# A change to a kernel

A Trainium2 kernel in Tile. Each change is traced through the code before it is run; then its result is given, and at the end why.

## The inputs

From the reference program:

~~~python
D_MODEL = 1024
BATCH = 1
SEQ = 256
DEPTH = 2
GRID_W = 64
CTX_LEN = 256
N_BRANCHES = 3
HG_HEADS = 4
HG_DK = 128
HG_DV = 128
HG_KDIM = HG_HEADS * HG_DK
HG_WIDTH = HG_HEADS * HG_DV
HG_CHUNK = 64
ATT_HEADS = 8
ATT_KV_HEADS = 2
HEAD_DIM = 64
ATT_GROUP = ATT_HEADS // ATT_KV_HEADS
ATT_WIDTH = ATT_HEADS * HEAD_DIM
ATT_KV_WIDTH = ATT_KV_HEADS * HEAD_DIM
ROPE_THETA = 10000.0
ROPE_PAIRS_AXIS = HEAD_DIM // 4
Q_BLOCK = 128
LRU_WIDTH = 512
LRU_BLOCKS = 8
LRU_BLOCK_W = LRU_WIDTH // LRU_BLOCKS
CONV_W = 4
RG_C = 8.0
D_FF = 2816
N_EXPERTS = 8
TOP_K = 2
EPS = 1e-6
IN_SIZES = (HG_KDIM, HG_KDIM, HG_KDIM, HG_WIDTH, HG_WIDTH,
            ATT_WIDTH, ATT_KV_WIDTH, ATT_KV_WIDTH,
            LRU_WIDTH, LRU_WIDTH,
            N_BRANCHES * D_MODEL)
IN_DIM = sum(IN_SIZES)
F32 = jnp.float32
kernel_name = 'hybrid_hgrn2_gqa_rglru_moe_dit'
~~~

The reference program's inputs, by name, type and shape:

~~~text
x: float32 [1, 256, 1024]
c: float32 [1, 1024]
ctx: float32 [1, 256, 1024]
c_ctx: float32 [1024]
ada_w: float32 [2, 1024, 6144]
ada_b: float32 [2, 6144]
mix_norm_w: float32 [2, 1024]
ffn_norm_w: float32 [2, 1024]
w_in: float32 [2, 1024, 7424]
hg_lb_logits: float32 [2, 2, 512]
hg_norm_w: float32 [2, 512]
q_norm_w: float32 [2, 64]
k_norm_w: float32 [2, 64]
lru_conv_w: float32 [2, 4, 512]
lru_conv_b: float32 [2, 512]
lru_wa: float32 [2, 2, 8, 64, 64]
lru_ba: float32 [2, 2, 512]
lru_wx: float32 [2, 2, 8, 64, 64]
lru_bx: float32 [2, 2, 512]
lru_lambda: float32 [2, 2, 512]
w_br_a: float32 [2, 512, 1024]
w_br_b: float32 [2, 512, 1024]
w_br_c: float32 [2, 512, 1024]
w_out: float32 [2, 1024, 1024]
ffn_w_gate: float32 [1, 1024, 2816]
ffn_w_up: float32 [1, 1024, 2816]
ffn_w_down: float32 [1, 2816, 1024]
router_w: float32 [1, 1024, 8]
moe_w_gate: float32 [1, 8, 1024, 2816]
moe_w_up: float32 [1, 8, 1024, 2816]
moe_w_down: float32 [1, 8, 2816, 1024]
final_norm_w: float32 [1024]
~~~

## The kernel

This version passes the check below. Parts that the changes do not touch are left out, as marked.

~~~python
import contextlib
import math
from contextlib import ExitStack
import numpy as np
import concourse.bass as bass
import concourse.tile as tile
from concourse import mybir
from concourse._compat import with_exitstack
F32 = mybir.dt.float32
F32R = mybir.dt.float32r
I32 = mybir.dt.int32
AF = mybir.ActivationFunctionType
ALU = mybir.AluOpType
AX = mybir.AxisListType
PSUM = bass.MemoryType.PSUM
P = 128
KD = 8
NE = 8
FT = 22
EPS = 1e-6
ACT_SETS = {AF.Exp: 6, AF.Ln: 6, AF.Sigmoid: 2, AF.Tanh: 2, AF.Silu: 18}
V_ADAB, V_MIX, V_FFN, V_FIN = 0, 96, 112, 128
V_LB, V_HGW, V_QN, V_KN = 136, 152, 160, 162
V_CW, V_CB, V_BA, V_BX, V_LAM = 164, 196, 204, 220, 236
NVEC = 252
C_ID, C_BD, C_ROT, C_COS, C_SIN = 0, 128, 256, 384, 640
C_IOTA = 896
NCST = 1024
C_I64, C_RNK, C_CAP, C_TRI, C_LT8 = (NCST + o for o in (0, 128, 192, 256, 384))
NCSM = NCST + 448
RANKS = (0, 4, 1, 5, 2, 6, 3, 7)
CAPS = (128, 64, 128, 64, 128, 64, 128, 64)
LEVELS = (0, 1, 2, 4, 8, 16)
def host_constants():
# ... lines 35 to 55 left out
    c[:, C_CAP:C_CAP + 64] = np.tile(np.array(CAPS), 8)[None]
# ... lines 57 to 67 left out
def host_layout(x, c, ctx, c_ctx, ada_w, ada_b, mix_norm_w, ffn_norm_w, w_in, hg_lb_logits, hg_norm_w,
# ... lines 69 to 71 left out
    def tiles(w, kt, cols):
        k, n = w.shape
        return w.reshape(k // (kt * P), kt, P, n // cols, cols).transpose(3, 0, 2, 1, 4).reshape(-1, P, kt * cols)
    def chan(v, n):
        return v.reshape(-1, n, P).transpose(2, 0, 1).reshape(P, -1)
    out = {}
    xs = np.concatenate([ctx[0], x[0]], axis=0)
# ... lines 79 to 87 left out
    qperm = np.concatenate([np.concatenate([heads[j], heads[4 + j]]) for j in range(4)])
    def cols(kind, h):
        if kind == "qg":
            return np.concatenate([128 * h + np.arange(128), 2048 + 128 * h + np.arange(128)])
        if kind == "f":
            return np.concatenate([512 + 128 * h + np.arange(128), 1024 + 128 * h + np.arange(128)])
        if kind == "bq":
            return 2560 + qperm[256 * h:256 * h + 256]
        base = {"v": 1536, "kv": 3072, "cx": 3328, "cg": 3840, "ma": 4352, "mb": 5376, "mc": 6400}[kind]
        return base + 256 * h + np.arange(256)
# ... lines 98 to 104 left out
    moe = np.empty((NE, 33, P, 2048), np.float32)
# ... lines 106 to 140 left out
W_IN_ORDER = [
# ... lines 142 to 145 left out
    [("cx", 0), ("cx", 1), ("v", 0), ("qg", 0), ("v", 1), ("f", 0), ("kv", 0), ("qg", 1), ("cg", 0),
     ("cg", 1), ("bq", 0), ("qg", 2), ("f", 1), ("mc", 0), ("mc", 1), ("mc", 2), ("bq", 1), ("mc", 3),
     ("qg", 3), ("f", 3), ("mb", 0), ("f", 2), ("mb", 1), ("mb", 2), ("mb", 3), ("ma", 0), ("ma", 1),
     ("ma", 2), ("ma", 3)],
]
PLAN = {
    "moe": (4, 1),
    "ps": (3, 3, 1, 1),
    "ffn": (4, 0),
    "mix": ((0, 0), (0, 1)),
    "fa": 11,
    "pre": 4,
    "hold": 5,
    "ff": (1, 1),
    "sg": 1,
    "tt": 2,
    "td": 2,
    "slots": (3, 5, 8),
    "pk": 3,
    "gd": 1,
    "sd": 8,
    "dv": ([], [4, 5, 6, 7, 8, 9, 10, 11, 12, 13, 14, 15, 16, 17, 18]),
    "al": 2,
    "pc": ((), ()),
# ... lines 170 to 173 left out
def tile_kernel(ctx: ExitStack, tc: tile.TileContext, xT, cT, cR, ada_w, w_in, w_br, w_out, ffn_gu, ffn_d, router,
                moe, lru_bd, vec, cst, lmask, outT, dbg=None):
    nc = tc.nc
    V, S, G, T = nc.vector, nc.scalar, nc.gpsimd, nc.tensor
    def dump(name, ap):
        if dbg is not None and name in dbg:
            nc.gpsimd.dma_start(dbg[name], ap)
    const = ctx.enter_context(tc.tile_pool(name="const", bufs=1))
    wpool = ctx.enter_context(tc.tile_pool(name="wpool", bufs=3))
    hpool = ctx.enter_context(tc.tile_pool(name="hpool", bufs=1))
    adp = ctx.enter_context(tc.tile_pool(name="adp", bufs=2))
    xpool = ctx.enter_context(tc.tile_pool(name="xpool", bufs=8))
    tpool = ctx.enter_context(tc.tile_pool(name="tpool", bufs=2))
    psum = ctx.enter_context(tc.tile_pool(name="psum", bufs=1, space=PSUM))
    cnt = [0]
    def nm(s):
        cnt[0] += 1
        return f"{s}_{cnt[0]}"
    def pt(tag, bufs, shape=(P, 512)):
        return psum.tile(list(shape), F32, tag=tag, name=nm(tag), bufs=bufs)
    n_pj, n_pm, n_po, n_pa = PLAN["ps"]
    def pj(shape=(P, 512)):
        return pt("pj", n_pj, shape)
    def pm(shape=(P, 512)):
        return pt("pm", n_pm, shape)
    def pa():
        return pt("pa", n_pa) if n_pa else pm()
    cs_in = const.tile([P, KD, 2], F32, name="cs_in")
    nc.sync.dma_start(cs_in, cT)
    vv = const.tile([P, NVEC], F32, name="vv")
    nc.sync.dma_start(vv, vec)
    xts = []
    for k in range(KD):
        x_t = xpool.tile([P, 512], F32, tag="xm", name=nm("x"))
# ... lines 208 to 210 left out
    cc = const.tile([P, NCST], F32, name="cc")
    lm = const.tile([P, 2, len(LEVELS), 32], I32, name="lm")
    ident = cc[:, C_ID:C_ID + P]
# ... lines 214 to 217 left out
    iota = cc[:, C_IOTA:C_IOTA + P]
    def vcol(off):
        return vv[:, off:off + 1]
    epsc = const.tile([P, 1], F32, name="epsc")
    V.memset(epsc, EPS)
    oned = const.tile([P, P], F32, name="oned")
    V.memset(oned, 1.0 / 1024.0)
    onev = const.tile([P, P], F32, name="onev")
    V.memset(onev, 1.0 / 128.0)
    def sigmoid(out, in_, bias=0.0):
        S.activation(out, in_, AF.Sigmoid, bias=bias)
    csil = const.tile([P, KD, 32], F32, name="csil")
    G.memset(csil, 0.0)
    sg = const.tile([P, KD, 2], F32, name="sg")
    sigmoid(sg, cs_in)
    V.tensor_tensor(csil[:, :, 0:2], sg, cs_in, ALU.mult)
    s8 = const.tile([P, 16], F32, name="s8")
    s8n = const.tile([P, 16], F32, name="s8n")
    lam = vv[:, V_LAM:V_LAM + 16]
    tl = tpool.tile([P, 16], F32, tag="rstd", name="tl")
    S.activation(tl, lam, AF.Abs)
    S.activation(tl, tl, AF.Exp, scale=-1.0)
    lw = tpool.tile([P, 3, 16], F32, tag="tmp", name="lw")
# ... lines 241 to 248 left out
    V.tensor_tensor(tl, tl, lw[:, 0], ALU.mult)
    V.scalar_tensor_tensor(tl, lam, 0.0, tl, ALU.min, ALU.subtract)
    V.tensor_scalar(s8, tl, 8.0, None, ALU.mult)
    V.tensor_scalar(s8n, tl, -8.0, None, ALU.mult)
    s8d = const.tile([P, 16], F32, name="s8d")
    V.tensor_scalar(s8d, tl, 16.0, None, ALU.mult)
    tiny = const.tile([P, 1], F32, name="tiny")
    V.memset(tiny, 1e-37)
    lb = const.tile([P, 4, 8], F32, name="lb")
    l0, l1 = vv[:, V_LB:V_LB + 8], vv[:, V_LB + 8:V_LB + 16]
    V.tensor_tensor(lb[:, 0], l0, l1, ALU.max)
    V.tensor_tensor(lb[:, 1], l0, lb[:, 0], ALU.subtract)
    V.tensor_tensor(lb[:, 2], l1, lb[:, 0], ALU.subtract)
    S.activation(lb[:, 1:3], lb[:, 1:3], AF.Exp)
    V.tensor_tensor(lb[:, 0], lb[:, 1], lb[:, 2], ALU.add)
    V.reciprocal(lb[:, 3], lb[:, 0])
    V.tensor_tensor(lb[:, 1], lb[:, 1], lb[:, 3], ALU.mult)
    V.tensor_tensor(lb[:, 2], lb[:, 2], lb[:, 3], ALU.mult)
    V.tensor_tensor(lb[:, 2], lb[:, 1], lb[:, 2], ALU.add)
    V.tensor_tensor(lb[:, 2], lb[:, 2], lb[:, 1], ALU.subtract)
    V.tensor_scalar(lb[:, 3], lb[:, 2], -1.0, 1.0, ALU.mult, ALU.add)
    lb_v, lb_n = lb[:, 2], lb[:, 3]
    more = {"pool": None, "raw": 0, "sp": 0, "own": []}
    turn = {"raw": 0, "sp": 0}
    def more_buffers(pool, n_raw, n_split):
        more.update(pool=pool, raw=n_raw, sp=n_split)
    def take(kind, base):
        turn[kind] += 1
        own = more["own"] if kind == "raw" else []
        return wpool if turn[kind] % (base + more[kind] + len(own)) < base else more["pool"]
    def load(ap, n=2048):
        if more["own"]:
            j = turn["raw"] % (3 + more["raw"] + len(more["own"]))
            if j in PLAN["slots"]:
                turn["raw"] += 1
                r = more["own"][PLAN["slots"].index(j)]
                nc.sync.dma_start(r[:, :n], ap)
                return r
        p = take("raw", 3)
        r = p.tile([P, 2048], F32, tag="raw", name=nm("raw"), bufs=3 if p is wpool else more["raw"])
        nc.sync.dma_start(r[:, :n], ap)
        return r
    def split(src, shape):
        p = take("sp", 2)
        n = 2 if p is wpool else more["sp"]
        hi = p.tile([P] + list(shape), F32R, tag="whi", name=nm("whi"), bufs=n)
        lo = p.tile([P] + list(shape), F32R, tag="wlo", name=nm("wlo"), bufs=n)
        with tc.high_priority():
            S.activation(hi, src, AF.Copy)
            V.tensor_tensor(lo, src, hi.bitcast(F32), ALU.subtract)
        return hi, lo
    def mm3(ps, w, h, n, first=True, last=True):
        (whi, wlo), (hhi, hlo) = w, h
        for k in range(n):
            T.matmul(ps, whi(k), hhi(k), start=first and k == 0, stop=False)
            T.matmul(ps, whi(k), hlo(k), start=False, stop=False)
            T.matmul(ps, wlo(k), hhi(k), start=False, stop=last and k == n - 1)
    def pair_fn(hi, lo, f):
        return (lambda k: f(hi, k)), (lambda k: f(lo, k))
    mods = [const.tile([P, 48, 2], F32, name=f"mods{i}") for i in range(2)]
    coefs = [[const.tile([P, KD, 2], F32, name=f"coef{i}{n}") for n in range(2)] for i in range(2)]
    def ada(i, n, raw=None):
        if raw is None:
            raw = load(ada_w[i, n])
        raw = raw.rearrange("p (k c) -> p k c", k=KD)
        ps = pm()
        for k in range(KD):
            g = k % 4
            T.matmul(ps[32 * g:32 * g + 32, :256], csil[:, k, :], raw[:, k], start=k < 4, stop=k >= 4,
                     tile_position=(0, 32 * g))
        a = tpool.tile([P, 256], F32, tag="ada", name=nm("ada"), bufs=2)
        V.tensor_copy(a, ps[:, :256])
        return lambda: ada_end(i, n, a)
    def ada_rows(i, n, rows_c, scratch):
        raw = load(ada_w[i, n]).rearrange("p (q k) -> p q k", q=2)
        o = adp.tile([P, 2, 2], F32, tag="o", name=nm("o"))
        for q in range(2):
            for r in range(2):
                V.scalar_tensor_tensor(scratch if r == 0 else raw[:, q], raw[:, q], 1.0, rows_c[:, r], ALU.mult,
                                       ALU.mult, accum_out=o[:, q, r:r + 1])
        ada_bias(i, n, o)
    def ada_end(i, n, a):
        pp = pm((P, 2, P))
        for q in range(2):
            T.transpose(pp[:, q], a[:, q * P:(q + 1) * P], ident)
        o = mods[i][:, 2 * n:2 * n + 2]
        V.tensor_reduce(o, pp.rearrange("p q (g r) -> p q r g", r=32)[:, :, 0:2], AX.X, ALU.add)
        ada_bias(i, n, o)
    def ada_bias(i, n, src):
        o = mods[i][:, 2 * n:2 * n + 2]
        bias = vv[:, V_ADAB + 48 * i + 2 * n:V_ADAB + 48 * i + 2 * n + 2, None]
        V.tensor_tensor(o, src, bias.to_broadcast([P, 2, 2]), ALU.add)
        for w, off, n0 in ((0, V_MIX + 8 * i, 4), (1, V_FFN + 8 * i, 16)):
            if n0 <= n < n0 + 4:
                q = 2 * (n - n0)
                V.scalar_tensor_tensor(coefs[i][w][:, q:q + 2], o, 1.0,
                                       vv[:, off + q:off + q + 2, None].to_broadcast([P, 2, 2]), ALU.add, ALU.mult)
    pending, early, ends, on_rows = [], [], [], []
    def filler(n=1):
        for _ in range(n):
            if pending and pending[0][1] in PLAN["dv"][pending[0][0]]:
                ada_rows(*pending.pop(0), *on_rows)
            elif pending:
                ends.append(ada(*pending.pop(0)))
                if len(ends) > 1:
                    ends.pop(0)()
    def flush():
        while ends:
            ends.pop(0)()
    def rstd_of(ps, n):
        r = tpool.tile([P, 512], F32, tag="rstd", name=nm("rstd"))
        S.activation(r[:, :n], ps[:, :n], AF.Ln, bias=epsc)
        S.activation(r[:, :n], r[:, :n], AF.Exp, scale=-0.5)
        return r
    class Norm:
        def __init__(self, n, direct=None, rows=False):
            self.n, self.k, self.direct, self.rows = n, 0, direct, rows
            if direct:
                return
            self.acc = tpool.tile([P, 512], F32, tag="rstd", name=nm("acc"))[:, :n]
        def add(self, x):
            n = self.n
            if self.direct:
                sq = tpool.tile([P, 512], F32, tag="tmp", name=nm("sq"))[:, :n]
# ... lines 373 to 381 left out
            if self.k:
                sq = tpool.tile([P, 512], F32, tag="tmp", name=nm("sq"))[:, :n]
# ... lines 384 to 399 left out
    def modulate(tiles, norm, a, sh, scratch=None):
        hi = hpool.tile([P, KD, 512], F32R, tag="hhi", name=nm("hhi"))
        lo = hpool.tile([P, KD, 512], F32R, tag="hlo", name=nm("hlo"))
# ... lines 403 to 414 left out
    BOTH = ((0, 0, 256, 1), (256, 256, 256, 0))
    def mixers(i, h, mp, new_merged):
        hhi, hlo = h
# ... lines 418 to 420 left out
        def wk(tag, bufs=1, shape=(P, 512), dt=F32):
            bufs = PLAN["b"][i].get(tag, bufs)
            return mp.tile(list(shape), dt, tag=tag, name=nm(tag), bufs=bufs)
        def project(raw, j, t0):
            w = split(raw.rearrange("p (k c) -> p k c", k=KD)[:, :, j * P:(j + 1) * P], (KD, P))
            ps = pj()
            mm3(ps[:, :512 - t0], pair_fn(*w, lambda t, k: t[:, k]),
                pair_fn(hhi, hlo, lambda t, k: t[:, k, t0:512]), KD)
            return ps
        def put_y(y, j, src):
            hi, lo = wk("yhi", 6, (P, n_o), F32R), wk("ylo", 6, (P, n_o), F32R)
            S.activation(hi, src, AF.Copy)
            V.tensor_tensor(lo, src, hi.bitcast(F32), ALU.subtract)
            y[0][j], y[1][j] = hi, lo
# ... lines 435 to 437 left out
        def silu_of(ps, tag, bufs):
            o = wk(tag, bufs, (P, n_o))
            e = tpool.tile([P, 512], F32, tag="tmp", name=nm("si"))
            with tc.high_priority():
                S.activation(o, ps[:, :n_o], AF.Copy)
            sigmoid(e[:, :n_o], o)
            V.tensor_tensor(o, o, e[:, :n_o], ALU.mult)
            return o
        def natural(ps, tag, bufs):
            vt = tpool.tile([P, 512], F32, tag="tmp", name=nm("vt"))
            with tc.high_priority():
                S.activation(vt, ps, AF.Copy)
            pp = pm((P, 4, P))
            for c in range(4):
                T.transpose(pp[:, c], vt[:, c * P:(c + 1) * P], ident)
            o = wk(tag, bufs, (P, 4, P))
            V.tensor_copy(o, pp)
            return o
# ... lines 456 to 471 left out
        def hgrn_pre(d, hd, fps):
            f, kk = wk("h_f", 3), wk("h_k", 3)
            with tc.high_priority():
                S.activation(f, fps, AF.Sigmoid)
                S.activation(kk, fps, AF.Sigmoid, scale=-1.0)
            if i == 1:
                c = 4 * d + hd
                V.tensor_scalar(f, f, lb_n[:, c:c + 1], lb_v[:, c:c + 1], ALU.mult, ALU.add)
                V.tensor_scalar(kk, kk, lb_n[:, c:c + 1], None, ALU.mult)
            return f, kk
        def hgrn_main(d, hd, f, kk, o):
            q, vn = q_sb[hd], v_nat[hd]
            order = (0, 1, 2, 3) if d == 0 else (1, 0, 3, 2)
# ... lines 485 to 494 left out
            def compact(l, b):
                if pcs[l // nb] is None:
                    pcs[l // nb] = pm((P, nb, n_c, 32))
                ps = pcs[l // nb]
                for c in range(n_c):
                    for j in range(4):
                        t0 = c * P + 32 * j
                        T.matmul(ps[32 * j:32 * j + 32, l % nb, c, :], ko[:, t0:t0 + 32], b[:, t0:t0 + 32],
                                 start=True, stop=True, tile_position=(0, 32 * j))
                V.copy_predicated(sc, lm[:, d, l, None, :].to_broadcast([P, n_c, 32]), ps[:, l % nb])
# ... lines 505 to 554 left out
        def hgrn_finish(hd, o):
            o = o[:, :n_o]
            sq = wk("h_o", 1, (P, n_o))
            S.activation(sq, o, AF.Square)
            ps = pm()
            T.matmul(ps[:, :n_o], onev, sq, start=True, stop=True)
            r = rstd_of(ps, n_o)[:, :n_o]
            V.scalar_tensor_tensor(sq, o, vcol(V_HGW + 4 * i + hd), r, ALU.mult, ALU.mult)
            V.tensor_tensor(sq, sq, g_sb[hd], ALU.mult)
            put_y(ya, hd, sq)
        def lru(j, xps):
# ... lines 566 to 580 left out
            for d in range(2):
# ... lines 582 to 588 left out
                u = xpool.tile([P, 512], F32, tag="xm", name=nm("u")) if i == 0 else wk("l_u", 6)
# ... lines 590 to 613 left out
        def lru_gate(j, gps):
            g, t = wk("l_g", 4)[:, :n_o], wk("l_a", 2)[:, :n_o]
            with tc.high_priority():
                S.activation(g, gps[:, :n_o], AF.Copy)
            S.activation(t, g, AF.Square)
            V.tensor_scalar(t, t, 0.044715, 1.0, ALU.mult, ALU.add)
            V.tensor_tensor(t, t, g, ALU.mult)
            S.activation(t, t, AF.Sigmoid, scale=2.0 * math.sqrt(2.0 / math.pi))
            V.tensor_tensor(t, t, g, ALU.mult)
            V.tensor_tensor(t, t, hs[j][:, first:], ALU.mult)
            put_y(yc, j, t)
# ... lines 625 to 639 left out
        rows = [slice(64 * hh, 64 * hh + 64) for hh in range(2)]
        def stack(src, hh, hi, lo):
            S.activation(hi, src[rows[hh]], AF.Copy)
            V.tensor_tensor(lo, src[rows[hh]], hi.bitcast(F32), ALU.subtract)
        def keys(kps):
            kf = wk("h_k", 3)
            head_norm(kps, 0, vcol(V_KN + i), kf)
            kv_sb["k"] = []
            for hh in range(2):
                hi, lo, here, there = wk("a_kh", 2, dt=F32R), wk("a_kl", 2, dt=F32R), rows[hh], rows[1 - hh]
                stack(kf, hh, hi[here], lo[here])
                S.activation(hi[there], kf[here], AF.Copy)
                S.activation(lo[there], lo[here].bitcast(F32), AF.Copy)
                kv_sb["k"].append((hi, lo))
# ... lines 654 to 663 left out
            def scores(tq, hh):
                n, ps = P * (2 if tq < 2 else 4), pm()
                (hi, lo), qh = kv_sb["k"][hh], q[hh][:, (tq - c0) * P:(tq - c0 + 1) * P]
                T.matmul(ps[:, :n], qh, hi[:, :n], start=True, stop=False)
                T.matmul(ps[:, :n], qh, lo[:, :n], start=False, stop=True)
                pss.append(ps)
# ... lines 670 to 713 left out
        for n, (kind, half) in enumerate(W_IN_ORDER[i]):
# ... lines 715 to 757 left out
        mhi = hpool.tile([P, KD, 512], F32R, tag="hhi", name=nm("mhi"))
        mlo = hpool.tile([P, KD, 512], F32R, tag="hlo", name=nm("mlo"))
# ... lines 760 to 763 left out
    def add_residual(dst, ps, i, gj, m, halves):
        for (s0, d0, w, c) in halves:
            V.scalar_tensor_tensor(dst[:, s0:s0 + w], ps[:, d0:d0 + w], mods[i][:, gj + m, c:c + 1],
                                   dst[:, s0:s0 + w], ALU.mult, ALU.add)
    def out_proj(i, mh, xt, n, halves, norm, each=None):
        for c in range(4):
            raw = load(w_out[i, c])
# ... lines 771 to 784 left out
    norm = Norm(512)
# ... lines 786 to 790 left out
    for k, tg in ((0, "hlo"), (2, "hhi")):
        raw = hpool.tile([P, 2, 2048], F32, tag=tg, name=nm("ada0"))
# ... lines 793 to 809 left out
    with tc.tile_pool(name="mix0", bufs=1) as mp:
        more_buffers(mp, *PLAN["mix"][0])
        mh = mixers(0, h, mp, lambda: xpool.tile([P, 512], F32, tag="xm", name=nm("mg")))
        more_buffers(None, 0, 0)
    xts = []
    for k in range(KD):
        x_t = xpool.tile([P, 512], F32, tag="xm", name=nm("x"))
        S.dma_start(x_t, xT[:, k, :])
        xts.append(x_t)
    norm = out_proj(0, mh, xts, 512, BOTH, Norm(512))
# ... lines 820 to 825 left out
    with tc.tile_pool(name="ffn", bufs=1) as fp:
        more_buffers(fp, *PLAN["ffn"])
        def act():
            return fp.tile([P, 512], F32, tag="act", name=nm("act"), bufs=3)
        rows_c, scratch = (fp.tile([P] + s_, F32, tag=tg, name=tg) for tg, s_ in (("rc", [2, 1024]), ("scr", [1024])))
# ... lines 831 to 834 left out
        norm = Norm(512)
        for hf in range(2):
            ahi, alo = [], []
            for t in range(11 * hf, 11 * hf + 11):
# ... lines 839 to 850 left out
                ahi.append(fp.tile([P, 512], F32R, tag="ahi", name=nm("ahi"), bufs=PLAN["fa"]))
                alo.append(fp.tile([P, 512], F32R, tag="alo", name=nm("alo"), bufs=PLAN["fa"]))
# ... lines 853 to 872 left out
    with tc.tile_pool(name="mix1", bufs=1) as mp:
        more_buffers(mp, *PLAN["mix"][1])
        h = modulate(xts, norm, coefs[1][0], mods[1][:, 0:8],
                     lambda: mp.tile([P, 512], F32, tag="h_f", name=nm("mt"), bufs=PLAN["b"][1].get("h_f", 3)))
# ... lines 877 to 883 left out
    mo = ctx.enter_context(tc.tile_pool(name="moe", bufs=1))
    filler(len(pending))
    flush()
    LAT = ((256, 0, 256, 0),)
    xl = [t[:, 256:] for t in xts]
    a2, sh2 = coefs[1][1], mods[1][:, 24:32]
    def mt(shape, tag, bufs=1, dt=F32):
        return mo.tile([P] + list(shape), dt, tag=tag, name=nm(tag), bufs=bufs)
    iota64 = cm[:, :P]
    tri, lt8 = cm[:, C_TRI - NCST:C_LT8 - NCST], cm[:, C_LT8 - NCST:NCSM - NCST]
    rnk, cap = (cm[:, o - NCST:o - NCST + 64].rearrange("p (s e) -> p s e", e=NE) for o in (C_RNK, C_CAP))
    eid = iota[:, None, :NE].to_broadcast([P, NE, NE])
    rta, rts, rtc = mt((KD, NE), "rta"), mt((KD, NE), "rts"), mt((NE,), "rtc")
    V.tensor_tensor(rta, rt, a2[:, :, 0:1].to_broadcast([P, KD, NE]), ALU.mult)
    V.tensor_tensor(rts, rt, sh2[:, :, 0:1].to_broadcast([P, KD, NE]), ALU.mult)
    pc = pm((P, KD, NE))
    T.matmul(pc, onev, rts, start=True, stop=True)
    V.tensor_reduce(rtc, pc.rearrange("p k e -> p e k"), AX.X, ALU.add)
    V.tensor_scalar(rtc, rtc, 128.0, None, ALU.mult)
    pl = pt("po", 1, (P, 2, NE))
    pqs = [pm((P, 4, P)) for _ in range(4)]
    def rows_of(m):
        for t in range(2):
            T.matmul(pl[:, t], xl[m][:, t * P:(t + 1) * P], rta[:, m], start=m + t == 0, stop=m == KD - 1,
                     skip_group_check=True)
            T.transpose(pqs[2 * t + m // 4][:, m % 4], xl[m][:, t * P:(t + 1) * P], ident)
    S.activation(mt((1,), "most"), epsc, AF.Exp)
    norm = out_proj(1, mh, xts, 256, LAT, Norm(256, rows=True), rows_of)
    for k in range(KD):
        dump(f"x3_{k}", xts[k])
    with tc.high_priority():
        lg = mt((2, NE), "lg")
        for t in range(2):
            V.scalar_tensor_tensor(lg[:, t], pl[:, t], norm.r[:, t:t + 1], rtc, ALU.mult, ALU.add)
        gt, eq = mt((2, NE, NE), "gt"), mt((2, NE, NE), "eq")
        lj, le = lg[:, :, None, :].to_broadcast([P, 2, NE, NE]), lg[:, :, :, None].to_broadcast([P, 2, NE, NE])
        V.tensor_tensor(gt, lj, le, ALU.is_gt)
        V.tensor_tensor(eq, lj, le, ALU.is_equal)
        V.tensor_tensor(eq, eq, lt8.rearrange("p (e j) -> p e j", j=NE)[:, None].to_broadcast([P, 2, NE, NE]), ALU.mult)
        V.tensor_tensor(gt, gt, eq, ALU.add)
        sel, wgt, pos = mt((2, NE), "sel"), mt((2, NE), "wgt"), mt((2, NE), "pos")
        V.tensor_reduce(sel, gt, AX.X, ALU.add)
        V.tensor_scalar(sel, sel, 1.5, None, ALU.is_lt)
        mx = mt((4, 2), "mx")
        V.tensor_reduce(mx[:, 0], lg, AX.X, ALU.max)
        V.tensor_tensor(wgt, lg, mx[:, 0, :, None].to_broadcast([P, 2, NE]), ALU.subtract)
        S.activation(wgt, wgt, AF.Exp)
        V.tensor_tensor(wgt, wgt, sel, ALU.mult)
        V.tensor_reduce(mx[:, 1], wgt, AX.X, ALU.add)
        V.reciprocal(mx[:, 2], mx[:, 1])
        V.tensor_tensor(wgt, wgt, mx[:, 2, :, None].to_broadcast([P, 2, NE]), ALU.mult)
        pp = pm((P, 3, NE))
        T.matmul(pp[:, 0:2], tri, sel, start=True, stop=False)
        T.matmul(pp[:, 1], onev, sel[:, 0], start=False, stop=True)
        V.tensor_scalar(pos, pp[:, 0:2], 128.0, None, ALU.mult)
    hn = [mt((2, 1024), "hn0", 1, F32R), mt((2, 1024), "hn1", 1, F32R)]
    for t in range(2):
        for q in range(2):
            hv, lv = (x[:, t, 512 * q:512 * q + 512].rearrange("p (k c) -> p k c", k=4) for x in hn)
            r = norm.r[:, t:t + 1]
            S.activation(hv, pqs[2 * t + q], AF.Copy, scale=r)
            V.scalar_tensor_tensor(lv, pqs[2 * t + q], r, hv.bitcast(F32), ALU.mult, ALU.subtract)
    pp = pm((P, 3, NE))
    T.matmul(pp[:, 2], onev, sel[:, 0], start=True, stop=False)
    T.matmul(pp[:, 2], onev, sel[:, 1], start=False, stop=True)
    cnt_, rk = mt((NE,), "cnt"), mt((NE,), "rtc")
    rgq = mt((2, NE, NE), "eq")
    rg, rq = rgq[:, 0], rgq[:, 1]
    with tc.high_priority():
        V.tensor_scalar(cnt_, pp[:, 2], 128.0, None, ALU.mult)
        V.tensor_copy(rk, cnt_)
        V.tensor_scalar(rk[:, 0:1], cnt_[:, 0:1], 1024.0, None, ALU.add)
        rj, re_ = rk[:, None, :].to_broadcast([P, NE, NE]), rk[:, :, None].to_broadcast([P, NE, NE])
        V.tensor_tensor(rg, rj, re_, ALU.is_gt)
        V.tensor_tensor(rq, rj, re_, ALU.is_equal)
        V.tensor_tensor(rq, rq, lt8.rearrange("p (e j) -> p e j", j=NE), ALU.mult)
        V.tensor_tensor(rg, rg, rq, ALU.add)
        rank = mt((NE,), "rank")
        V.tensor_reduce(rank, rg, AX.X, ALU.add)
        at = mt((NE, NE), "rts")
        V.tensor_tensor(at, rnk, rank[:, None, :].to_broadcast([P, NE, NE]), ALU.is_equal)
        chosen = []
        for src in (sel, pos, wgt):
            w3 = mt((2, NE, NE), "gt")
            V.tensor_tensor(w3, at[:, None].to_broadcast([P, 2, NE, NE]), src[:, :, None, :].to_broadcast([P, 2, NE, NE]),
                            ALU.mult)
            chosen.append(mt((2, NE), "by" + str(len(chosen))))
            V.tensor_reduce(chosen[-1], w3, AX.X, ALU.add)
        sel_s, pos_s, wgt_s = chosen
        num = mt((NE,), "mx")
        V.tensor_tensor(rq, at, eid, ALU.mult)
        V.tensor_reduce(num, rq, AX.X, ALU.add)
        V.tensor_scalar(num, num, 0.0, float(NE - 1), ALU.max, ALU.min)
        num_i = mt((NE,), "num_i", 1, I32)
        V.tensor_copy(num_i, num)
    cape = mt((NE,), "cape")
    V.tensor_tensor(rq, at.rearrange("p s e -> p e s"), cap, ALU.mult)
    V.tensor_reduce(cape, rq, AX.X, ALU.add)
    V.tensor_tensor(cnt_, cnt_, cape, ALU.subtract)
    most = mt((1,), "most")
    V.tensor_reduce(most, cnt_, AX.X, ALU.max)
    V.tensor_scalar(most, most, 0.0, 256.0, ALU.max, ALU.min)
    most_i = mt((1,), "most_i", 1, I32)
    V.tensor_copy(most_i, most)
    DOWN = [(0, k) for k in range(FT)] + [(1, 20), (1, 21)] + [(1, k) for k in range(20)]
    PARTS = ((0, 0), (0, 1), (1, 0), (1, 1))
    xg = mt((2, KD, P), "xg", 1, F32R)
    whole = hpool.tile([P, 2, 2048], F32, tag="hhi", name="whole")
    xs = whole[:, 0, :512].rearrange("p (k c) -> p k c", k=KD)
    a64 = whole[:, 0, 512:].rearrange("p (g q c) -> p g q c", g=6, q=2)
    more_buffers(mo, *PLAN["moe"])
    own = hpool.tile([P, 2, 2048], F32, tag="hlo", name="own")
    more["own"] = [own[:, 0], whole[:, 1], own[:, 1]]
    home = {}
    def home_of(s_):
        if s_ == 0:
            return 0
        if s_ not in home:
            home[s_] = nc.values_load(num_i[0:1, s_:s_ + 1], engines=[mybir.EngineType.SP], min_val=0, max_val=NE - 1,
                                      skip_runtime_bounds_check_because="clamped to 0..7 before it is stored")
        return home[s_]
    def pick(pr):
        oh = mt((2, 2, P), "oh", 1, F32R)
        for t in range(2):
            for ee in range(2):
                e = 2 * pr + ee
                V.tensor_scalar(oh[:, t, ee], iota64 if ee else iota, pos_s[:, t, e:e + 1], sel_s[:, t, e:e + 1],
                                ALU.is_equal, ALU.mult)
        return oh
    def gather(k, oh, turns):
        pg = pm()[:, :192]
        for n, (s_, t) in enumerate(PARTS):
            T.matmul(pg, hn[s_][:, t, k * P:(k + 1) * P], oh[:, t].rearrange("p e s -> p (e s)")[:, :192],
                     start=n == 0, stop=n == 3)
        x = tpool.tile([P, 512], F32, tag="tmp", name=nm("x"))[:, :P]
        with tc.high_priority():
            for o, src in ((x, pg[:, :P]), (xs[:, k], pg[:, P:])):
                if turns and k % 2:
                    V.tensor_scalar(o, src, a2[:, k, 0:1], sh2[:, k, 0:1], ALU.mult, ALU.add)
                else:
                    S.activation(o, src, AF.Identity, scale=a2[:, k, 0:1], bias=sh2[:, k, 0:1])
            S.activation(xg[:, 0, k], x, AF.Copy)
            V.tensor_tensor(xg[:, 1, k], x, xg[:, 0, k].bitcast(F32), ALU.subtract)
    def scatter_rows(pr, oh):
        ohf = oh.bitcast(F32)
        pw = pm((P, 2))
        ws = mt((2,), "ws", 2)
        pt_ = pm((P, 2, 2, P))
        oT = mt((2, 2, P), "oT", 1, F32R)
        for ee in range(2):
            for t in range(2):
                T.matmul(pw[:, ee:ee + 1], ohf[:, t, ee], wgt_s[:, t, 2 * pr + ee:2 * pr + ee + 1],
                         start=t == 0, stop=t == 1)
                T.transpose(pt_[:, ee, t], ohf[:, t, ee], ident)
        V.tensor_copy(ws, pw)
        S.activation(oT, pt_, AF.Copy)
        return ws, oT
    def expert(e, oh, st, choose, early):
        pr, ee = divmod(e, 2)
        at_ = home_of(e)
        if ee:
            return expert64(e, at_, oh, st, choose, early)
        xv = [xg[:, s_] for s_ in range(2)]
        aT, turn_ = [], []
        for g in range(6):
# ... lines 1049 to 1051 left out
            for u in range(2):
                ps = pj() if g % 2 else pt(("po", "pa")[u], 1)
                for c in range(8 // kc):
                    n = 4 * g + 2 * u + c if g < 5 else 20 + u
                    raw = load(moe[at_, n]).rearrange("p (k c) -> p k c", k=kc)
                    for k0 in range(0, kc, kc // 2):
                        if turn_ and 4 * (kc * c + k0) >= kc * PLAN["tt"]:
                            turn_.pop()()
                        hi, lo = split(raw[:, k0:k0 + kc // 2], (kc // 2, w))
                        for k in range(kc // 2):
                            kk = kc * c + k0 + k
                            T.matmul(ps[:, :w], xv[0][:, kk], hi[:, k], start=kk == 0, stop=False)
                            T.matmul(ps[:, :w], xv[1][:, kk], hi[:, k], start=False, stop=False)
                            T.matmul(ps[:, :w], xv[0][:, kk], lo[:, k], start=False, stop=kk == 7)
                pss.append(ps)
            a = tpool.tile([P, 512], F32, tag="rstd", name=nm("act"))
            S.activation(a[:, :w], pss[0][:, :w], AF.Silu)
            V.tensor_tensor(a[:, :w], a[:, :w], pss[1][:, :w], ALU.mult)
            def turned(a=a, nt=w // P):
                pq = pm((P, 4, P))
                for q in range(nt):
                    T.transpose(pq[:, q], a[:, q * P:(q + 1) * P], ident)
                hi, lo = mt((4, P), "ahi", 6, F32R), mt((4, P), "alo", 6, F32R)
                S.activation(hi[:, :nt], pq[:, :nt], AF.Copy)
                V.tensor_tensor(lo[:, :nt], pq[:, :nt], hi[:, :nt].bitcast(F32), ALU.subtract)
                aT.append((hi, lo))
            turn_.append(turned)
            if g == PLAN["pk"]:
                choose()
            if g == PLAN["sg"]:
                if late:
                    late.pop()()
                st.update(zip(("ws", "oT"), scatter_rows(pr, oh)))
        pd = [pm(), pm()]
        for c in range(11):
            raw = load(moe[at_, 22 + c]).rearrange("p (k c) -> p k c", k=4)
            early(c - PLAN["gd"])
            for k in range(4):
                h_, kk = DOWN[4 * c + k]
                if turn_ and 4 * c + k == 2 * PLAN["td"]:
                    turn_.pop()()
                if k % 2 == 0:
                    hi, lo = split(raw[:, k:k + 2], (2, 512))
                ahi, alo = (x[:, kk % 4] for x in aT[kk // 4])
                first, last = (kk == 0, kk == 21) if h_ == 0 else (kk == 20, kk == 19)
                T.matmul(pd[h_], ahi, hi[:, k % 2], start=first, stop=False)
                T.matmul(pd[h_], alo, hi[:, k % 2], start=False, stop=False)
                T.matmul(pd[h_], ahi, lo[:, k % 2], start=False, stop=last)
            if c == PLAN["sd"]:
                scatter(e, 0, pd[0], st["ws"], st["oT"])
        late.append(lambda: scatter(e, 1, pd[1], st["ws"], st["oT"]))
    def expert64(e, at_, oh, st, choose, early):
        aT, turn_ = {}, []
        for g in range(6):
            w = 512 if g < 5 else 256
            kc, hw = (4 if g < 5 else 8), w // 2
            ps = pj((P, 2, 256))
            for u in range(2):
                for c in range(8 // kc):
                    raw = load(moe[at_, 4 * g + 2 * u + c if g < 5 else 20 + u]).rearrange("p (k c) -> p k c", k=kc)
                    for k in range(kc):
                        kk = kc * c + k
                        for h_ in range(2):
                            T.matmul(ps[64 * h_:64 * h_ + 64, u, :hw], xs[:, kk], raw[:, k, h_ * hw:(h_ + 1) * hw],
                                     start=u + kk == 0, stop=u == 1 and kk == 7, tile_position=(0, 64 * h_),
                                     skip_group_check=True)
                    if turn_:
                        turn_.pop()()
            a = tpool.tile([P, 512], F32, tag="rstd", name=nm("act"))[:, :hw]
            S.activation(a, ps[:, 0, :hw], AF.Silu)
            V.tensor_tensor(a, a, ps[:, 1, :hw], ALU.mult)
            def turned(a=a, g=g, nt=hw // P):
                pq = pm((P, 4, P))
                for q in range(nt):
                    T.transpose(pq[:, q], a[:, q * P:(q + 1) * P], ident)
                o = a64[:, g]
                S.activation(o[:, :nt], pq[:, :nt], AF.Copy)
                for h_ in range(2):
                    for q in range(nt):
                        aT[4 * g + nt * h_ + q] = o[:, q, 64 * h_:64 * h_ + 64]
            turn_.append(turned)
            if g == PLAN["pk"]:
                choose()
            if g == PLAN["sg"] and late:
                late.pop()()
        if e == NE - 1:
            S.activation(mt((1,), "most"), a[:, 0:1], AF.Exp, scale=0.0)
        pd = [pm(), pm()]
        for c in range(11):
            raw = load(moe[at_, 22 + c]).rearrange("p (k c) -> p k c", k=4)
            early(c - PLAN["gd"])
            for k in range(4):
                h_, kk = DOWN[4 * c + k]
                if turn_ and c == 1:
                    turn_.pop()()
                r = kk % 2
                first, last = (kk < 2, kk >= 20) if h_ == 0 else (kk >= 20, 18 <= kk < 20)
                T.matmul(pd[h_][64 * r:64 * r + 64], aT[kk], raw[:, k], start=first, stop=last,
                         tile_position=(0, 64 * r), skip_group_check=True)
            if c == PLAN["sd"]:
                scatter(e, 0, pd[0], st["ws"], st["oT"])
        late.append(lambda: scatter(e, 1, pd[1], st["ws"], st["oT"]))
    def scatter(e, h_, pd, ws, oT):
        ee = e % 2
        ov = oT[:, ee].rearrange("p t c -> p (t c)")
        y = mt((2, 512), "y", 1, F32R)
        S.activation(y[:, 0], pd, AF.Copy, scale=ws[:, ee:ee + 1])
        V.scalar_tensor_tensor(y[:, 1], pd, ws[:, ee:ee + 1], y[:, 0].bitcast(F32), ALU.mult, ALU.subtract)
        for m in range(0, 4, 2):
            ps = pm((P, 2, 256))
            for q in range(2):
                for s_ in range(2):
                    T.matmul(ps[:, q], y[:, s_, (m + q) * P:(m + q + 1) * P], ov, start=s_ == 0, stop=s_ == 1)
            for q in range(2):
                x = xl[4 * h_ + m + q]
                V.scalar_tensor_tensor(x, ps[:, q], mods[1][:, 40 + 4 * h_ + m + q, 0:1], x, ALU.mult, ALU.add)
                if e == NE - 1:
                    norm.add(x)
    def write_out():
        out_t = mt((KD, 256), "raw", PLAN["moe"][0])
        for k in range(KD):
            V.scalar_tensor_tensor(out_t[:, k], xl[k], vcol(V_FIN + k), norm.r, ALU.mult, ALU.mult)
            if k % 2:
                nc.sync.dma_start(outT[:, k - 1:k + 1], out_t[:, k - 1:k + 1])
    norm = Norm(256, lambda: pt("po", 1))
    late, ohs = [], [pick(0)]
    for k in range(KD):
        gather(k, ohs[0], True)
    for pr in range(4):
        st = {}
        for ee in range(2):
            def choose():
                if ee and pr < 3:
                    ohs.append(pick(pr + 1))
            def ahead(k):
                if ee and pr < 3 and 0 <= k < KD:
                    gather(k, ohs[pr + 1], False)
            expert(2 * pr + ee, ohs[pr], st, choose, ahead)
    late.pop()()
    more["own"] = []
    write_out()
    n_most = nc.values_load(most_i[0:1, 0:1], min_val=0, max_val=256)
    with tc.If(n_most > 0):
        for e in range(NE):
            oh = mt((2, P), "oh", 1)
            shp = mt((2,), "ws", 2)
            V.tensor_scalar(shp, pos[:, :, e], cape[:, e:e + 1], None, ALU.subtract)
            for t in range(2):
                V.tensor_scalar(oh[:, t], iota, shp[:, t:t + 1], sel[:, t, e:e + 1], ALU.is_equal, ALU.mult)
            xe = hpool.tile([P, KD, P], F32, tag="hhi", name=nm("xe"))
            for k in range(KD):
                pg = pm()
                for n, (s_, t) in enumerate(PARTS):
                    T.matmul(pg[:, :P], hn[s_][:, t, k * P:(k + 1) * P].bitcast(F32), oh[:, t],
                             start=n == 0, stop=n == 3)
                S.activation(xe[:, k], pg[:, :P], AF.Identity, scale=a2[:, k, 0:1], bias=sh2[:, k, 0:1])
            pw = pm((P, 2))
            ws = mt((2,), "ws", 2)
            po_ = pm((P, 2, P))
            oT = mt((2, P), "oT", 1)
            for t in range(2):
                T.matmul(pw[:, 0:1], oh[:, t], wgt[:, t, e:e + 1], start=t == 0, stop=t == 1)
                T.transpose(po_[:, t], oh[:, t], ident)
            V.tensor_copy(ws[:, 0:1], pw[:, 0:1])
            V.tensor_copy(oT, po_)
            ae = hpool.tile([P, FT, P], F32, tag="hlo", name=nm("ae"))
            for g in range(6):
# ... lines 1219 to 1221 left out
                for u in range(2):
                    ps = pj()
                    for c in range(8 // kc):
                        n = 4 * g + 2 * u + c if g < 5 else 20 + u
                        raw = load(moe[e, n]).rearrange("p (k c) -> p k c", k=kc)
                        for k in range(kc):
                            kk = kc * c + k
                            T.matmul(ps[:, :w], xe[:, kk], raw[:, k], start=kk == 0, stop=kk == 7)
                    pss.append(ps)
                a = tpool.tile([P, 512], F32, tag="rstd", name=nm("act"))
# ... lines 1232 to 1253 left out
        norm = Norm(256, pm)
# ... lines 1255 to 1257 left out
def place_act_tables(nc):
    for block in nc.main_func.blocks:
        cur, at = None, 0
        for ins in list(block.instructions):
            if isinstance(ins, mybir.InstActivation) and ins.func in ACT_SETS and ACT_SETS[ins.func] != cur:
                cur = ACT_SETS[ins.func]
                block.instructions.insert(at, mybir.InstLoadActFuncSet(
                    name=nc.get_next_instruction_name(), engine=mybir.EngineType.Activation, act_func_set_id=cur))
                at += 1
            at += 1
_INS = ["xT", "cT", "cR", "ada_w", "w_in", "w_br", "w_out", "ffn_gu", "ffn_d", "router", "moe", "lru_bd", "vec", "cst",
        "lmask"]
def kernel(**inputs):
# ... lines 1271 to 1276 left out
    for name in _INS:
        a = np.ascontiguousarray(packed[name])
        arrays[f"in_{name}_dram"] = a
        args.append(nc.dram_tensor(f"in_{name}_dram", a.shape, mybir.dt.from_np(a.dtype), kind="ExternalInput").ap())
    args.append(nc.dram_tensor("out_0_dram", (P, KD, 256), F32, kind="ExternalOutput").ap())
# ... lines 1282 to 1288 left out
~~~

## The check

Each version is built for the chip and then run in the instruction-level simulator with its race detector on. The run must end, and the outputs must be finite and agree with the reference within bounds. A version can fail by a data race, a semaphore race, a deadlock, NaN or inf, wrong values, a read of memory that it has not written, or a refusal by the build. The simulator fills memory that was never written with NaN and refuses most reads of bytes that still belong to an earlier tile. Tile gives a tile its slot at its first write; tiles of one tag take their slots in the order in which the code first writes them, while other ready work may be reordered; a deadlock over slots is found when the kernel is built.

## Change 1, to the kernel above

~~~diff
--- before.py
+++ after.py
@@ -149,7 +149,7 @@
      ("ma", 2), ("ma", 3)],
 ]
 PLAN = {
-    "moe": (4, 1),
+    "moe": (5, 1),
     "ps": (3, 3, 1, 1),
     "ffn": (4, 0),
     "mix": ((0, 0), (0, 1)),
@@ -160,7 +160,7 @@
     "sg": 1,
     "tt": 2,
     "td": 2,
-    "slots": (3, 5, 8),
+    "ring": "mmmmmwww0123",
     "pk": 3,
     "gd": 1,
     "sd": 8,
@@ -268,24 +268,23 @@
     V.tensor_tensor(lb[:, 2], lb[:, 2], lb[:, 1], ALU.subtract)
     V.tensor_scalar(lb[:, 3], lb[:, 2], -1.0, 1.0, ALU.mult, ALU.add)
     lb_v, lb_n = lb[:, 2], lb[:, 3]
-    more = {"pool": None, "raw": 0, "sp": 0, "own": []}
+    more = {"pool": None, "raw": 0, "sp": 0, "own": [], "ring": ""}
     turn = {"raw": 0, "sp": 0}
     def more_buffers(pool, n_raw, n_split):
         more.update(pool=pool, raw=n_raw, sp=n_split)
     def take(kind, base):
         turn[kind] += 1
-        own = more["own"] if kind == "raw" else []
-        return wpool if turn[kind] % (base + more[kind] + len(own)) < base else more["pool"]
+        return wpool if turn[kind] % (base + more[kind]) < base else more["pool"]
     def load(ap, n=2048):
-        if more["own"]:
-            j = turn["raw"] % (3 + more["raw"] + len(more["own"]))
-            if j in PLAN["slots"]:
-                turn["raw"] += 1
-                r = more["own"][PLAN["slots"].index(j)]
-                nc.sync.dma_start(r[:, :n], ap)
-                return r
-        p = take("raw", 3)
-        r = p.tile([P, 2048], F32, tag="raw", name=nm("raw"), bufs=3 if p is wpool else more["raw"])
+        if more["ring"]:
+            kind = more["ring"][turn["raw"] % len(more["ring"])]
+            turn["raw"] += 1
+            p = {"w": wpool, "m": more["pool"]}.get(kind)
+            r = more["own"][int(kind)] if p is None else None
+        else:
+            p, r = take("raw", 3), None
+        if r is None:
+            r = p.tile([P, 2048], F32, tag="raw", name=nm("raw"), bufs=3 if p is wpool else more["raw"])
         nc.sync.dma_start(r[:, :n], ap)
         return r
     def split(src, shape):
@@ -901,8 +900,10 @@
     V.tensor_reduce(rtc, pc.rearrange("p k e -> p e k"), AX.X, ALU.add)
     V.tensor_scalar(rtc, rtc, 128.0, None, ALU.mult)
     pl = pt("po", 1, (P, 2, NE))
-    pqs = [pm((P, 4, P)) for _ in range(4)]
+    pqs = [pm((P, 4, P)) for _ in range(3)]
     def rows_of(m):
+        if m == 4:
+            pqs.append(pj((P, 4, P)))
         for t in range(2):
             T.matmul(pl[:, t], xl[m][:, t * P:(t + 1) * P], rta[:, m], start=m + t == 0, stop=m == KD - 1,
                      skip_group_check=True)
@@ -936,13 +937,57 @@
         T.matmul(pp[:, 0:2], tri, sel, start=True, stop=False)
         T.matmul(pp[:, 1], onev, sel[:, 0], start=False, stop=True)
         V.tensor_scalar(pos, pp[:, 0:2], 128.0, None, ALU.mult)
-    hn = [mt((2, 1024), "hn0", 1, F32R), mt((2, 1024), "hn1", 1, F32R)]
+    hn = mt((2, 1024), "hn")
     for t in range(2):
         for q in range(2):
-            hv, lv = (x[:, t, 512 * q:512 * q + 512].rearrange("p (k c) -> p k c", k=4) for x in hn)
-            r = norm.r[:, t:t + 1]
-            S.activation(hv, pqs[2 * t + q], AF.Copy, scale=r)
-            V.scalar_tensor_tensor(lv, pqs[2 * t + q], r, hv.bitcast(F32), ALU.mult, ALU.subtract)
+            S.activation(hn[:, t, 512 * q:512 * q + 512].rearrange("p (k c) -> p k c", k=4), pqs[2 * t + q], AF.Copy,
+                         scale=norm.r[:, t:t + 1])
+    DOWN = [(0, k) for k in range(FT)] + [(1, 20), (1, 21)] + [(1, k) for k in range(20)]
+    xg = mt((2, KD, P), "xg", 1, F32R)
+    xs = [xts[k // 4][:, 64 * (k % 4):64 * (k % 4) + 64] for k in range(KD)]
+    a64 = [xts[2 + g][:, :256].rearrange("p (q c) -> p q c", q=2) for g in range(6)]
+    whole = hpool.tile([P, 2, 2048], F32, tag="hhi", name="whole")
+    own = hpool.tile([P, 2, 2048], F32, tag="hlo", name="own")
+    more_buffers(mo, *PLAN["moe"])
+    more.update(own=[own[:, 0], whole[:, 0], own[:, 1], whole[:, 1]], ring=PLAN["ring"])
+    turn["raw"] = 0
+    home = {}
+    def home_of(s_):
+        if s_ == 0:
+            return 0
+        if s_ not in home:
+            home[s_] = nc.values_load(num_i[0:1, s_:s_ + 1], engines=[mybir.EngineType.SP], min_val=0, max_val=NE - 1,
+                                      skip_runtime_bounds_check_because="clamped to 0..7 before it is stored")
+        return home[s_]
+    def pick(pr, parts=(0, 1), oh=None):
+        oh = mt((2, 2, P), "oh") if oh is None else oh
+        for t in range(2):
+            for ee in parts:
+                e = 2 * pr + ee
+                ps_, se = (pos, sel) if e == 0 else (pos_s, sel_s)
+                V.tensor_scalar(oh[:, t, ee], iota64 if ee else iota, ps_[:, t, e:e + 1], se[:, t, e:e + 1],
+                                ALU.is_equal, ALU.mult)
+        return oh
+    def gather(k, oh, parts=(0, 1), turns=False):
+        lo, hi = P * parts[0], P + (P // 2) * parts[-1]
+        pg = pm()[:, :hi - lo]
+        for t in range(2):
+            T.matmul(pg, hn[:, t, k * P:(k + 1) * P], oh[:, t].rearrange("p e s -> p (e s)")[:, lo:hi],
+                     start=t == 0, stop=t == 1)
+        with tc.high_priority():
+            x = tpool.tile([P, 512], F32, tag="tmp", name=nm("x"))[:, :P] if 0 in parts else None
+            for ee in parts:
+                o, src = (x, pg[:, :P]) if ee == 0 else (xs[k], pg[:, P - lo:])
+                if turns and k % 2:
+                    V.tensor_scalar(o, src, a2[:, k, 0:1], sh2[:, k, 0:1], ALU.mult, ALU.add)
+                else:
+                    S.activation(o, src, AF.Identity, scale=a2[:, k, 0:1], bias=sh2[:, k, 0:1])
+            if 0 in parts:
+                S.activation(xg[:, 0, k], x, AF.Copy)
+                V.tensor_tensor(xg[:, 1, k], x, xg[:, 0, k].bitcast(F32), ALU.subtract)
+    ohs = [pick(0, (0,))]
+    for k in range(KD):
+        gather(k, ohs[0], (0,), True)
     pp = pm((P, 3, NE))
     T.matmul(pp[:, 2], onev, sel[:, 0], start=True, stop=False)
     T.matmul(pp[:, 2], onev, sel[:, 1], start=False, stop=True)
@@ -985,56 +1030,16 @@
     V.tensor_scalar(most, most, 0.0, 256.0, ALU.max, ALU.min)
     most_i = mt((1,), "most_i", 1, I32)
     V.tensor_copy(most_i, most)
-    DOWN = [(0, k) for k in range(FT)] + [(1, 20), (1, 21)] + [(1, k) for k in range(20)]
-    PARTS = ((0, 0), (0, 1), (1, 0), (1, 1))
-    xg = mt((2, KD, P), "xg", 1, F32R)
-    whole = hpool.tile([P, 2, 2048], F32, tag="hhi", name="whole")
-    xs = whole[:, 0, :512].rearrange("p (k c) -> p k c", k=KD)
-    a64 = whole[:, 0, 512:].rearrange("p (g q c) -> p g q c", g=6, q=2)
-    more_buffers(mo, *PLAN["moe"])
-    own = hpool.tile([P, 2, 2048], F32, tag="hlo", name="own")
-    more["own"] = [own[:, 0], whole[:, 1], own[:, 1]]
-    home = {}
-    def home_of(s_):
-        if s_ == 0:
-            return 0
-        if s_ not in home:
-            home[s_] = nc.values_load(num_i[0:1, s_:s_ + 1], engines=[mybir.EngineType.SP], min_val=0, max_val=NE - 1,
-                                      skip_runtime_bounds_check_because="clamped to 0..7 before it is stored")
-        return home[s_]
-    def pick(pr):
-        oh = mt((2, 2, P), "oh", 1, F32R)
-        for t in range(2):
-            for ee in range(2):
-                e = 2 * pr + ee
-                V.tensor_scalar(oh[:, t, ee], iota64 if ee else iota, pos_s[:, t, e:e + 1], sel_s[:, t, e:e + 1],
-                                ALU.is_equal, ALU.mult)
-        return oh
-    def gather(k, oh, turns):
-        pg = pm()[:, :192]
-        for n, (s_, t) in enumerate(PARTS):
-            T.matmul(pg, hn[s_][:, t, k * P:(k + 1) * P], oh[:, t].rearrange("p e s -> p (e s)")[:, :192],
-                     start=n == 0, stop=n == 3)
-        x = tpool.tile([P, 512], F32, tag="tmp", name=nm("x"))[:, :P]
-        with tc.high_priority():
-            for o, src in ((x, pg[:, :P]), (xs[:, k], pg[:, P:])):
-                if turns and k % 2:
-                    V.tensor_scalar(o, src, a2[:, k, 0:1], sh2[:, k, 0:1], ALU.mult, ALU.add)
-                else:
-                    S.activation(o, src, AF.Identity, scale=a2[:, k, 0:1], bias=sh2[:, k, 0:1])
-            S.activation(xg[:, 0, k], x, AF.Copy)
-            V.tensor_tensor(xg[:, 1, k], x, xg[:, 0, k].bitcast(F32), ALU.subtract)
     def scatter_rows(pr, oh):
-        ohf = oh.bitcast(F32)
         pw = pm((P, 2))
         ws = mt((2,), "ws", 2)
         pt_ = pm((P, 2, 2, P))
         oT = mt((2, 2, P), "oT", 1, F32R)
         for ee in range(2):
             for t in range(2):
-                T.matmul(pw[:, ee:ee + 1], ohf[:, t, ee], wgt_s[:, t, 2 * pr + ee:2 * pr + ee + 1],
+                T.matmul(pw[:, ee:ee + 1], oh[:, t, ee], wgt_s[:, t, 2 * pr + ee:2 * pr + ee + 1],
                          start=t == 0, stop=t == 1)
-                T.transpose(pt_[:, ee, t], ohf[:, t, ee], ident)
+                T.transpose(pt_[:, ee, t], oh[:, t, ee], ident)
         V.tensor_copy(ws, pw)
         S.activation(oT, pt_, AF.Copy)
         return ws, oT
@@ -1076,6 +1081,10 @@
                 V.tensor_tensor(lo[:, :nt], pq[:, :nt], hi[:, :nt].bitcast(F32), ALU.subtract)
                 aT.append((hi, lo))
             turn_.append(turned)
+            if e + g == 0:
+                pick(0, (1,), oh)
+                for k in range(KD):
+                    gather(k, oh, (1,))
             if g == PLAN["pk"]:
                 choose()
             if g == PLAN["sg"]:
@@ -1112,7 +1121,7 @@
                     for k in range(kc):
                         kk = kc * c + k
                         for h_ in range(2):
-                            T.matmul(ps[64 * h_:64 * h_ + 64, u, :hw], xs[:, kk], raw[:, k, h_ * hw:(h_ + 1) * hw],
+                            T.matmul(ps[64 * h_:64 * h_ + 64, u, :hw], xs[kk], raw[:, k, h_ * hw:(h_ + 1) * hw],
                                      start=u + kk == 0, stop=u == 1 and kk == 7, tile_position=(0, 64 * h_),
                                      skip_group_check=True)
                     if turn_:
@@ -1124,7 +1133,7 @@
                 pq = pm((P, 4, P))
                 for q in range(nt):
                     T.transpose(pq[:, q], a[:, q * P:(q + 1) * P], ident)
-                o = a64[:, g]
+                o = a64[g]
                 S.activation(o[:, :nt], pq[:, :nt], AF.Copy)
                 for h_ in range(2):
                     for q in range(nt):
@@ -1174,9 +1183,7 @@
             if k % 2:
                 nc.sync.dma_start(outT[:, k - 1:k + 1], out_t[:, k - 1:k + 1])
     norm = Norm(256, lambda: pt("po", 1))
-    late, ohs = [], [pick(0)]
-    for k in range(KD):
-        gather(k, ohs[0], True)
+    late = []
     for pr in range(4):
         st = {}
         for ee in range(2):
@@ -1185,10 +1192,10 @@
                     ohs.append(pick(pr + 1))
             def ahead(k):
                 if ee and pr < 3 and 0 <= k < KD:
-                    gather(k, ohs[pr + 1], False)
+                    gather(k, ohs[pr + 1])
             expert(2 * pr + ee, ohs[pr], st, choose, ahead)
     late.pop()()
-    more["own"] = []
+    more["ring"] = ""
     write_out()
     n_most = nc.values_load(most_i[0:1, 0:1], min_val=0, max_val=256)
     with tc.If(n_most > 0):
@@ -1201,9 +1208,8 @@
             xe = hpool.tile([P, KD, P], F32, tag="hhi", name=nm("xe"))
             for k in range(KD):
                 pg = pm()
-                for n, (s_, t) in enumerate(PARTS):
-                    T.matmul(pg[:, :P], hn[s_][:, t, k * P:(k + 1) * P].bitcast(F32), oh[:, t],
-                             start=n == 0, stop=n == 3)
+                for t in range(2):
+                    T.matmul(pg[:, :P], hn[:, t, k * P:(k + 1) * P], oh[:, t], start=t == 0, stop=t == 1)
                 S.activation(xe[:, k], pg[:, :P], AF.Identity, scale=a2[:, k, 0:1], bias=sh2[:, k, 0:1])
             pw = pm((P, 2))
             ws = mt((2,), "ws", 2)
~~~

### Trace

1. The hunks in order.
- PLAN: `moe` goes from (4, 1) to (5, 1), and `slots` gives way to `ring`.
- `load`/`take`: the target comes from a 12-character ring over wpool `raw`, moe `raw` and the `own` views.
- `pqs`: three `pm` banks, and the fourth comes from `pj` at m == 4.
- `hn`: one F32 tile replaces the F32R pair. `xs` and `a64` move into `xts[..][:, :256]`. `whole` becomes two load targets. `pick` and `gather` take `parts`. Slot 0's gather moves before the rank chain.
- Old definitions are removed, and `scatter_rows` reads `oh` without a bitcast.
- `expert`: at e + g == 0, part 1 is picked and gathered.
- `expert64` uses `xs[kk]` and `a64[g]`.
- The tail, `more["ring"] = ""` and the overflow gather follow.

2. Space. `hn0`+`hn1` took 2 x 2 x 1024 x 4 = 16384 B per partition; `hn` takes 8192 B. The fifth moe `raw` adds 2048 x 4 = 8192 B. `oh` stays 2 x 2 x 128 x 4 = 2048 B in either dtype. `whole`, `own` and `xg` keep their sizes, and `xs` and `a64` allocate nothing. The net change is 0 B. `write_out` takes `raw` with `PLAN["moe"][0]` = 5, which agrees with `more["raw"]`.

3. The ring. "mmmmmwww0123" has 5 m, 3 w and 4 digits. Trips 0 to 4 take moe slots, 5 to 7 wpool slots, and 8 to 11 take own[:,0], whole[:,0], own[:,1], whole[:,1]; trip 12 is m again. Do two digits share bytes? The four views are disjoint halves of two [P, 2, 2048] tiles. Each raw is consumed inside its own c loop, so the refill twelve loads later has only finished code before it, and the tracked WAR dependency makes the DMA wait for those readers. Tags `hhi` and `hlo` earlier hold `mhi`/`mlo`; the first DMA into `whole` or `own` takes the slot after their release. No load lies between setting the ring and expert 0.

4. After `more["ring"] = ""`, `load` falls to `take("raw", 3)`, whose modulus is 3 + 5 = 8: residues 0..2 give wpool, 3..7 the moe pool. `own` is not consulted. Before the MoE the ring is "" and `own` was empty in the old formula, so mixer and FFN rotation is unchanged.

5. PSUM for `pqs`. PLAN["ps"] gives 3 + 3 + 1 + 1 = 8 banks. The index is 2*t + m//4: m = 0..3 writes 0 and 2; m = 4 appends index 3, then writes 1 at t = 0 and 3 at t = 1; m = 7 ends on the same two. So the append precedes its first write. The three `pm` banks are held until `hn` is written from them with `norm.r`, and one `pj` bank is also held. Can this starve out_proj? Its bank choice is left out. Any `pm` request between m = 4 and `norm.r` was already behind a fourth `pm` tile in the old code, so that side is no tighter. On the `pj` side two banks remain for later columns. The printed lines show no third simultaneous `pj` demand, but cannot exclude one.

6. The next `pp = pm(...)` needs a slot from pqs[0], pqs[2] or pqs[1]. Their readers, the `hn` activations, need `norm.r` only, not `pos` or `sel`. Those can issue first, so there is no cycle.

7. `hn` is fully written: t = 0, 1 and q = 0, 1 cover columns 0..511 and 512..1023 of each t. Scale `norm.r[:, t:t+1]` is [P, 1]. ScalarE reads PSUM and writes SBUF, which is legal. Gather matmuls then pair F32 `hn` with F32 `oh`, and two products replace four. Full F32 data is carried, so dropping the lo part loses nothing.

8. Slot 0 before ranking. `pick(0, (0,))` uses `pos` and `sel` column 0. Is slot 0 expert 0? `rk[:, 0:1]` gets cnt + 1024, so no count exceeds it and its rank is 0; RANKS[0] is 0, and `home_of(0)` returns 0. The chosen sums with a one-hot `at` would give the same values. `pos_s` is only evaluated when e != 0, so the unset name is not touched. The overflow branch still uses unranked `pos`, with `cape`.

9. Widths. parts (0,): lo 0, hi 128, pg 128 wide, reading only `oh` columns written by part 0. parts (1,): lo 128, hi 128 + 64 = 192, pg 64 wide, `pg[:, P - lo:]` starts at 0 and fits xs[k]'s 64 columns. parts (0, 1): 192 wide, second source at 128. Each matches its destination. `x` exists exactly when 0 is in parts.

10. When is part 1 of `oh` needed? In expert(0) at g = 0 it is picked and gathered for k = 0..7. `scatter_rows` reads both parts at g == PLAN["sg"] = 1, later in code. `pos_s` and `sel_s` are written before expert 0. Expert 1 reads `xs` after that. The next `oh` takes the single slot at g = 3 of the odd expert, after all old readers.

11. `xs` in xts: k = 0..3 fill xts[0] columns 0, 64, 128, 192; k = 4..7 fill xts[1]. a64[g] is xts[2 + g], g = 5 giving xts[7], all [P, 2, 128]. Does anyone still need columns 0..255? Printed readers after the second mixer use `xl` = columns 256..511, LAT begins at 256, and `dump` precedes the writes. So neither the residual nor the output is overwritten. `xts` stay alive through `xl`.

12. Reuse of these buffers: g = 5 has hw = 128, nt = 1, and `aT` indices are 20 and 21 from o[:, 0]. Gathers for the next pair run at c = 1..8 of the odd expert's down phase, after all gate matmuls on `xs`; WAR tracking orders them. a64 is read there and touched by no gather. For pr = 0 part 1, xg of expert 0 is not rewritten.

13. Names: DOWN, xg, home_of and pick precede their uses, and `ohs` is made before the closures. PARTS is gone and no printed reader remains. `num_i` is loaded on SP only from expert 1 on; its producers need no MoE weight load, so SP cannot wait on itself.

14. Weighing. No certain fault appears. The riskiest new access is the write of xs/a64 over the context halves, closed by `xl = [t[:, 256:] for t in xts]` and LAT. The residual doubt is the `pj` bank held through out_proj, whose lines are left out; a failure there would be a slot deadlock. The forecast is a pass.

Verdict before the run: it passes the check (chance of passing: 83 in 100).

### Result

The version passed the check. It also gave the right result on a Trainium2 chip.

## Why change 1 passed

A near version read memory that it had not written, or went out of bounds:

~~~text
RuntimeError: Attempt to read data for sbuf tensor oh_2121_13079 (id: 1589) accessed memory that's potentially conflicting with
  - l_bd_1410_8729 (line 422, id: 1068)
~~~

From that version to this one:

~~~diff
--- before.py
+++ after.py
@@ -1082,4 +1082,8 @@
                 aT.append((hi, lo))
             turn_.append(turned)
+            if e + g == 0:
+                pick(0, (1,), oh)
+                for k in range(KD):
+                    gather(k, oh, (1,))
             if g == PLAN["pk"]:
                 choose()
@@ -1187,8 +1191,4 @@
                 if ee and pr < 3:
                     ohs.append(pick(pr + 1))
-                elif pr + ee == 0:
-                    pick(0, (1,), ohs[0])
-                    for k in range(KD):
-                        gather(k, ohs[0], (1,))
             def ahead(k):
                 if ee and pr < 3 and 0 <= k < KD:
~~~

The most fragile place is `oh`, which is now filled in two parts. `ohs = [pick(0, (0,))]` writes only `oh[:, t, 0]`. The first reader of `oh[:, t, 1]` outside the gathers is `scatter_rows`, which loops `for ee in range(2)` and runs at `g == PLAN["sg"]`, that is g = 1.

This version writes part 1 under `if e + g == 0:` with `pick(0, (1,), oh)`, one group earlier, and also before its own gather reads columns 128 to 191. Expert 1's `xs` is therefore filled well before use.

The near version did the same work inside `choose()`, under `elif pr + ee == 0`. `choose()` is called at `g == PLAN["pk"]`, g = 3, so at g = 1 `scatter_rows` read a half of `oh` that nothing had written under that tile. The bytes still belonged to an earlier tile: the message names a read of `oh_2121_13079` against `l_bd_1410_8729`. The message does not name the reading instruction; by the code it is likely the matmul in `scatter_rows`.

The deciding rule, that most reads need an earlier write of those bytes under that tile's name, comes from the message and the stated check.

The trace in hindsight. The forecast was right. Step 10 decided it: part 1 is picked at g = 0, and `scatter_rows` reads both parts at `PLAN["sg"]` = 1. That is exactly the order the near version broke with g = 3. Step 14 named the `xs`/`a64` writes as the riskiest access; the near run shows that the split `oh` was at least as exposed. Step 5 rested on left-out `out_proj` lines, and step 11 partly did. The pass settles step 5's doubt about a slot deadlock in the build. The chip's right result supports step 11's claim that the context halves are free.

To carry over. When a tile's single fill is split into parts written at different points, list every reader that spans all parts and place each part's write before the first of them in code order, using the plan's real trigger values.
